# A change to a kernel

A Trainium2 kernel in raw Bass. Each change is traced through the code before it is run; then its result is given, and at the end why.

## The inputs

From the reference program:

~~~python
D_MODEL = 1024
BATCH = 1
SEQ = 1024
DEPTH = 1
DEC_BATCH = 8
DEC_SEQ = 1
PAST_LEN = 8192
PAGE_SIZE = 128
D_MIX = D_MODEL
CONV_CH = D_MIX // 2
GDN_HEADS = 4
GDN_HEAD_DIM = (D_MIX - CONV_CH) // GDN_HEADS
GDN_DIM = GDN_HEADS * GDN_HEAD_DIM
CONV_A_K = 3
CONV_QKV_K = 4
CHUNK = 64
N_META = 16
N_GROUPS = 4
EXPERTS_PER_GROUP = 8
N_EXPERTS = N_GROUPS * EXPERTS_PER_GROUP
TOP_K = 2
D_FF = 256
EPS = 1e-6
IN_SIZES = (CONV_CH, CONV_CH, CONV_CH, GDN_DIM, GDN_DIM, GDN_DIM, GDN_DIM, GDN_HEADS, GDN_HEADS)
N_IN = sum(IN_SIZES)
kernel_name = "hymba_conv_gdn_hmoe_step"
_drawn_inputs = setup_inputs
def setup_inputs(seed: int = 0) -> dict:
    key = jax.random.key(seed)
    ks = jax.random.split(key, 24)
    f32 = jnp.float32
    nrm = lambda k, shp, sc: jax.random.normal(k, shp, f32) * sc
    dt = jnp.exp(jax.random.uniform(ks[9], (DEPTH, GDN_HEADS), f32, math.log(1e-3), math.log(1e-1)))
    return {
        "x_prompt": nrm(ks[0], (BATCH, SEQ, D_MODEL), 1.0),
        "x_sample": nrm(ks[1], (DEC_BATCH, DEC_SEQ, D_MODEL), 1.0),
        "state_conv_a": nrm(ks[2], (DEPTH, DEC_BATCH, CONV_A_K - 1, CONV_CH), 1.0),
        "state_conv_qkv": nrm(ks[3], (DEPTH, DEC_BATCH, CONV_QKV_K - 1, 3 * GDN_DIM), 1.0),
        "state_ssm": nrm(ks[4], (DEPTH, DEC_BATCH, GDN_HEADS, GDN_HEAD_DIM, GDN_HEAD_DIM), 0.1),
        "meta_tokens": nrm(ks[5], (N_META, D_MODEL), 1.0),
        "norm_mix": 1.0 + nrm(ks[6], (DEPTH, D_MODEL), 0.02),
        "w_in": nrm(ks[7], (DEPTH, D_MODEL, N_IN), D_MODEL ** -0.5),
        "conv_a_w": nrm(ks[8], (DEPTH, CONV_A_K, CONV_CH), CONV_A_K ** -0.5),
        "conv_qkv_w": nrm(ks[10], (DEPTH, CONV_QKV_K, 3 * GDN_DIM), CONV_QKV_K ** -0.5),
        "a_log": jnp.log(jax.random.uniform(ks[11], (DEPTH, GDN_HEADS), f32, 1.0, 16.0)),
        "dt_bias": dt + jnp.log(-jnp.expm1(-dt)),
        "o_norm": 1.0 + nrm(ks[12], (DEPTH, GDN_HEAD_DIM), 0.02),
        "w_out": nrm(ks[13], (DEPTH, D_MIX, D_MODEL), D_MIX ** -0.5),
        "norm_ffn": 1.0 + nrm(ks[14], (DEPTH, D_MODEL), 0.02),
        "router_group_w": nrm(ks[15], (DEPTH, D_MODEL, N_GROUPS), D_MODEL ** -0.5),
        "router_group_b": nrm(ks[16], (DEPTH, N_GROUPS), 0.01),
        "router_expert_w": nrm(ks[17], (DEPTH, D_MODEL, N_EXPERTS), D_MODEL ** -0.5),
        "router_expert_b": nrm(ks[18], (DEPTH, N_EXPERTS), 0.01),
        "w_gate": nrm(ks[19], (DEPTH, N_EXPERTS, D_MODEL, D_FF), D_MODEL ** -0.5),
        "w_up": nrm(ks[20], (DEPTH, N_EXPERTS, D_MODEL, D_FF), D_MODEL ** -0.5),
        "w_down": nrm(ks[21], (DEPTH, N_EXPERTS, D_FF, D_MODEL), D_FF ** -0.5),
        "norm_final": 1.0 + nrm(ks[22], (D_MODEL,), 0.02),
    }
def setup_inputs(seed=0):
    import zlib
    import numpy as np
    out = dict(_drawn_inputs(seed))
    spreads = {}
    factors = {'o_norm': 3.777,
     'norm_ffn': 3.079,
     'router_group_b': 4.957,
     'router_expert_b': 4.272,
     'norm_final': 2.784}
    for name, (base, spread) in spreads.items():
        noise = np.random.default_rng([zlib.crc32(name.encode()), seed]).standard_normal(out[name].shape)
        drawn = base * np.exp(spread * noise) if base else spread * noise
        out[name] = __import__('jax').numpy.asarray(drawn.astype(out[name].dtype))
    for name, factor in factors.items():
        out[name] = (out[name] * factor).astype(out[name].dtype)
    return out
~~~

## The kernel

This version passes the check below. Parts that the changes do not touch are left out, as marked.

~~~python
import math
import concourse.bass as bass
from concourse import mybir
F32 = mybir.dt.float32
F32R = mybir.dt.float32r
I32 = mybir.dt.int32
U32 = mybir.dt.uint32
ALU = mybir.AluOpType
ACT = mybir.ActivationFunctionType
AX = mybir.AxisListType
P = 128
D = 1024
KD = D // P
SEQ, META, SAMPLES = 1024, 16, 8
PROMPT = SEQ + META
TOK = PROMPT + SAMPLES
ZC = 350
# ... lines 18 to 25 left out
KA, KQ = 3, 4
NBLK = 28
GRP, EPG, NE = 4, 8, 32
FF = 256
KF = FF // P
C = 128
# ... lines 32 to 36 left out
RLEN = 3 + PROMPT + SAMPLES * KQ
# ... lines 38 to 47 left out
        self.at = self.base
        self.count = 0
    def place(self, name, shape, dt=F32, at=None):
        size = 4
        for s in shape[1:]:
            size *= s
        where = self.at if at is None else at
        t = self.nc.alloc_sbuf_tensor_at(name, shape, dt, offset=where)
        assert where + size <= self.end, (name, where + size - self.end)
        self.next = (where + size + 31) // 32 * 32
        if at is None:
            self.at = self.next
        return t
# ... lines 61 to 64 left out
def later(i):
    return not isinstance(i, int) or i > 0
SPENT = (("x_in0", 48), ("x_in1", 48), ("x_in2", 48), ("norm_in", 16), ("ab_in", 16), ("w_landed0", 160),
# ... lines 68 to 83 left out
        self.sem, self.n, self.k = sem, n, k
    def at(self, done):
        return self.n * (done - 1) + self.k + 1
class Again:
    def __init__(self, sem, ended):
        self.sem, self.ended = sem, ended
    def at(self, value):
        return self.ended + value
# ... lines 92 to 104 left out
    def again_pair(self, name, n=2):
        return [self.again(f"{name}{k}") for k in range(n)]
    def rounds(self, name, n):
        return [Step(self(name), n, k) for k in range(n)]
    def pair(self, name, n=2):
        return [self(f"{name}{k}") for k in range(n)]
# ... lines 111 to 116 left out
    io = Shared()
    io.x, io.w_in, io.w_ab, io.conv_a, io.conv_q, io.hist_a, io.hist_q = x, w_in, w_ab, conv_a, conv_q, hist_a, hist_q
    io.ssm, io.a_log, io.dt_bias, io.o_norm, io.norm_mix, io.norm_ffn = ssm, a_log, dt_bias, o_norm, norm_mix, norm_ffn
    io.norm_ffn_t = norm_ffn_t
    io.norm_final, io.w_out, io.r_w, io.r_b, io.w_gate, io.w_up, io.w_down = (
        norm_final, w_out, r_w, r_b, w_gate, w_up, w_down)
    io.y, io.new_hist, io.new_ssm_prompt, io.new_ssm_sample = y, new_hist, new_ssm_prompt, new_ssm_sample
    b.psum = nc.alloc_psum_tensor("psum", [P, 8, 512], F32)
    b.h2_dram = nc.dram_tensor("h2_rows", (TOK, D), F32, kind="Internal").ap()
    b.ye = nc.dram_tensor("expert_rows", (2 * TOK, D), F32, kind="Internal").ap()
    b.ident = m.place("ident", [P, P])
    b.upto = m.place("upto", [P, P])
    b.before = m.place("before", [P, P])
# ... lines 130 to 153 left out
    m.at = (m.at + 63) // 64 * 64
    b.R1 = m.at
    front = front_parts(nc, m, s, b, io)
    layout(m, b)
    sample = sample_parts(nc, m, s, b, io)
# ... lines 159 to 162 left out
def bank4(ps, bank, m, n):
    return ps[0:m, bank, :].rearrange("p (h n) -> p h n", h=4)[:, :, 0:n]
# ... lines 165 to 168 left out
SB = 39
# ... lines 170 to 189 left out
    def step(ins):
        nonlocal n
        n += 1
        ins.then_inc(done, 1)
        pool.wait_ge(done, n)
    sel = nc.gpsimd.affine_select
    step(nc.gpsimd.memset(b.ident[:, :], 0.0))
    step(sel(out=b.ident[:, :], in_=b.ident[:, :], compare_op=ALU.not_equal, fill=1.0, base=0,
             pattern=[[-1, P]], channel_multiplier=1))
# ... lines 199 to 209 left out
    step(sel(out=b.upto[:, :], in_=b.upto[:, :], compare_op=ALU.is_ge, fill=0.0, base=0,
             pattern=[[1, P]], channel_multiplier=-1))
    step(sel(out=b.before[:, :], in_=b.before[:, :], compare_op=ALU.is_gt, fill=0.0, base=0,
             pattern=[[1, P]], channel_multiplier=-1))
    step(sel(out=b.negmask[:, :], in_=b.negmask[:, :], compare_op=ALU.is_ge, fill=NEG, base=0,
             pattern=[[1, P]], channel_multiplier=-1))
    step(sel(out=b.offmask[:, :, :], in_=b.offmask[:, :, :], compare_op=ALU.is_ge, fill=0.0, base=-SB,
             pattern=[[-SB, NS], [0, SB]], channel_multiplier=1))
    step(sel(out=b.valid[:, 8:9], in_=b.valid[:, 8:9], compare_op=ALU.is_gt, fill=0.0, base=LAST,
             pattern=[[0, 1]], channel_multiplier=-1))
    step(sel(out=b.real[:, :], in_=b.real[:, :], compare_op=ALU.is_gt, fill=0.0, base=LEN8,
             pattern=[[0, 1]], channel_multiplier=-1))
# ... lines 222 to 224 left out
def front_parts(nc, m, s, b, io):
    ps = b.psum
# ... lines 227 to 236 left out
    m.at = b.R1
# ... lines 238 to 242 left out
        at = m.at
# ... lines 244 to 246 left out
    raw = [m.place(f"raw{k}", [P, RLEN]) for k in two]
    b.acc_at = m.at
    acc = [m.place(f"acc{k}", [P, RLEN]) for k in range(3)]
    b.th_at = m.at
    th = [m.place(f"th{k}", [P, RLEN]) for k in two]
# ... lines 252 to 269 left out
    m.at = (m.at + 63) // 64 * 64
# ... lines 271 to 277 left out
    m.at = pool_a
# ... lines 279 to 291 left out
    m.at = max(m.at, end_a)
    m.at = (m.at + 63) // 64 * 64
    b.pool_b = pool_b = m.at
    ck, dt, at, er, nb = [], [], [], [], []
# ... lines 296 to 303 left out
    m.at = pool_i
# ... lines 305 to 309 left out
    m.at = pool_b
# ... lines 311 to 321 left out
    turned, hi_ok, lo_ok, wab_hi, wab_lo = s("turned"), s("hi_ok"), s("lo_ok"), s("wab_hi"), s("wab_lo")
    w_landed, wh_ok, wl_ok = s.pair("w_landed", 3), s("wh_ok"), s("wl_ok")
# ... lines 324 to 336 left out
    inv_ok, xt_ok, x_out = s("inv_ok"), s("xt_ok"), s("x_out")
# ... lines 338 to 362 left out
    b.wo, b.th = wo, th[1]
# ... lines 364 to 507 left out
        parts = make_constants(pool, nc, s, b)
# ... lines 509 to 533 left out
        def split(t):
            n = rows(t)
            for q in two:
                act.wait_ge(turned, 2 * t + q + 1)
                a_(hh[:, 4 * q:4 * q + 4, t * P:t * P + n], bank4(ps, turn_bank(t) + q, P, n),
                   ACT.Copy).then_inc(hi_ok, 1)
# ... lines 540 to 979 left out
    def tensor(pe):
        mm, tp = nc.tensor.matmul, nc.tensor.transpose
        def turn(t):
            n = rows(t)
            pe.wait_ge(normed, t + 1)
            if t >= 2:
                pe.wait_ge(lo_ok, 2 * (t - 2) + 2)
            for q in two:
                for j in range(4):
                    kk = 4 * q + j
                    ins = tp(ps[:, turn_bank(t) + q, j * P:j * P + n], hb[t % 2][0:n, kk * P:kk * P + P],
                             b.ident[0:n, 0:n])
                ins.then_inc(turned, 1)
# ... lines 993 to 1127 left out
        for k in range(4, len(UNITS)):
            unit(k)
            if k == 4:
                pe.wait_ge(ab_copied, 1)
                pe.wait_ge(scaled, 1)
                for t in range(10):
                    lo, n = (t * CH, length(t)) if t < NC else (PROMPT, SAMPLES)
# ... lines 1135 to 1171 left out
    b.C = b.B + 3 * small
    b.D = b.w_at + 4 * small - KD * small
    b.E = (b.acc_at + 4 * RLEN + 63) // 64 * 64 - 4 * small
    b.G = b.D + 2 * 24576
    b.J = b.inv_at + 2 * 4 * (KD - 1) * 256
    b.K = b.pool_a
    b.K1 = b.K + 4 * SAMPLES * H * P
    b.K2 = b.K1 + 3 * small
    b.L = b.pool_b
    assert b.C + 1664 <= b.D and b.D + KD * small <= b.E and b.E + 6 * small <= b.th_at and b.J + 1664 <= b.os_at
def sample_parts(nc, m, s, b, io):
    ps = b.psum
# ... lines 1184 to 1187 left out
    m.at = b.K2 + 2 * 768
# ... lines 1189 to 1198 left out
    pe1, pe2, pe3, pe4, scaled, mult = (s("s_vals"), s("s_products"), s("s_norms"), s("s_rows"), s("s_scaled"),
                                        s.pair("s_outer"))
# ... lines 1201 to 1209 left out
        def step(ins):
            n[0] += 1
            ins.then_inc(v, 1)
            dve.wait_ge(v, n[0])
# ... lines 1214 to 1220 left out
    def stored(eng):
        eng.wait_ge(s.again("s_state_out").sem, s.again("s_state_out").at(16))
    def spreads(dve):
        step = stepper(dve)
# ... lines 1225 to 1230 left out
        step = stepper(dve)
# ... lines 1232 to 1242 left out
        step = stepper(dve)
# ... lines 1244 to 1251 left out
        step = stepper(dve)
# ... lines 1253 to 1268 left out
    def scale(pool):
# ... lines 1270 to 1275 left out
    def norm(act):
        act.wait_ge(pe3, 1)
        nc.scalar.activation(rs[:, 0, :, :].rearrange("p b h -> p (b h)"), ps[:, 5, 0:SH], ACT.Ln,
                             scale=1.0 / P, bias=b.eps[:, :]).then_inc(a, 1)
        act.wait_ge(a, 1)
        nc.scalar.activation(rs[:, 1, :, :], rs[:, 0, :, :], ACT.Exp, scale=-0.5).then_inc(a, 1)
    def multiply_a(act):
        for k in range(HALF_S):
            act.wait_ge(pe4, k + 1)
            for h in range(H):
                ins = nc.scalar.activation(outer[:, k, h, :], ps[:, BANKS[k], h * P:h * P + P], ACT.Copy,
                                           scale=b.smp[:, H + h, k:k + 1])
# ... lines 1288 to 1327 left out
    f.load, f.store, f.stored, f.spreads, f.first = load, store, stored, spreads, first
    f.second, f.third = second, third
    f.y_ready, f.add, f.scale, f.norm, f.multiply_a, f.multiply_v = y_ready, add, scale, norm, multiply_a, multiply_v
# ... lines 1331 to 1337 left out
def route_parts(nc, m, s, b, io, sample):
    ps = b.psum
# ... lines 1340 to 1347 left out
    m.at = b.B
    xt = [m.place(f"xt{k}", [P, D]) for k in range(2)]
# ... lines 1350 to 1354 left out
    m.at = b.K1
# ... lines 1356 to 1358 left out
    m.at = b.J
# ... lines 1360 to 1362 left out
    m.at = (b.th_at + 63) // 64 * 64
# ... lines 1364 to 1374 left out
        r[name] = m.place("r_" + name, [P, k])
    one = m.place("r_one", [P, 8])
# ... lines 1377 to 1383 stand in the diff
    cmp_ = m.place("r_cmp", [P, 2 * T, NE])
    nov, incl, first, zero = (m.place("r_" + name, [P, NE]) for name in ("nov", "incl", "first", "zero"))
# ... lines 1386 to 1389 left out
    b.he_at = m.at
# ... lines 1391 to 1394 left out
    prod, turned, turned_c, logits, lg_ok, h2_out = (s("out_prod"), s("x1_turned"), s("x1_copied"), s("logits"),
                                                     s("lg_ok"), s.pair("h2_out"))
    y_hi_ok, y_lo_ok, w_hi_ok, w_lo_ok, rwf_ok = (s("y_hi_ok"), s("y_lo_ok"), s("wo_hi_ok"), s("wo_lo_ok"),
                                                  s("rwf_ok"))
    iota, vr, exped = s("r_iota"), s("r_vec"), s("r_exp")
# ... lines 1400 to 1407 stand in the diff
    def rows(t):
        return P if t < 8 else LAST
    def h2_stored(eng):
        eng.wait_ge(h2_out[0], 16 * 5)
        eng.wait_ge(h2_out[1], 16 * 4)
# ... lines 1413 to 1434 left out
    def sync(sp):
# ... lines 1436 to 1440 left out
        sp.dma_start(xt[1][:, :], io.x[P:2 * P, :]).then_inc(x_in[1], 16)
# ... lines 1442 to 1445 left out
        for t in range(1, T):
            n = rows(t)
            if t >= 2:
                sp.wait_ge(x1_ok, t - 1)
                sp.dma_start(xt[t % 2][0:n, :], io.x[t * P:t * P + n, :]).then_inc(x_in[t % 2], 16)
            if t == 3:
                load_pair(sp, 3)
            if t >= 1:
                k = rows(t - 1)
                sp.wait_ge(h2_ok, t)
# ... lines 1456 to 1473 stand in the diff
        kw = dict(allow_small_or_imprecise_dtypes=True)
        it(iw[:, :], pattern=[[-1, 8]], base=8, channel_multiplier=0, **kw)
        it(ib[:, :], pattern=[[1, OV]], base=1, channel_multiplier=0, **kw)
        it(ic[:, :], pattern=[[1, C]], base=0, channel_multiplier=0, **kw)
        it(thr[:, :], pattern=[[C, PARTS - 1]], base=C, channel_multiplier=0, **kw)
        for k in range(2):
            it(vals[:, 0, k, :], pattern=[[-P, T]], base=NOWHERE, channel_multiplier=-1, **kw)
            it(vals[:, 1, k, :], pattern=[[-P, T]], base=NOWHERE - k * TOK, channel_multiplier=-1, **kw)
# ... lines 1482 to 1493 stand in the diff
        def copy_turned(t):
            n = rows(t)
            for g in range(2):
                act.wait_ge(turned, 2 * t + g + 1)
                if t >= 1:
                    act.wait_ge(logits, t)
                a_(xtt[:, 4 * g:4 * g + 4, 0:n], bank4(ps, 4 + g, P, n), ACT.Copy).then_inc(turned_c, 1)
# ... lines 1501 to 1557 left out
        def step(ins):
            count[0] += 1
            ins.then_inc(vr, 1)
            dve.wait_ge(vr, count[0])
# ... lines 1562 to 1585 left out
        step = stepper(dve)
# ... lines 1587 to 1631 left out
        def place(t):
            dve.wait_ge(pos_ok, t + 1)
            tt(tmp2[:, :, :], o12[:, :, t, :], bc1(ps[:, 6, 0:NE], 2), ALU.mult).then_inc(rank_ok, 1)
            dve.wait_ge(rank_ok, t + 1)
            step(red(rank[:, :, t], tmp2[:, :, :], AX.X, ALU.add))
            if t >= 1:
                dve.wait_ge(tabled, t)
            tt(in_slot[:, :, :], bc(rank[:, :, t], C), bc1(ic[:, :], 2), ALU.is_equal).then_inc(slot_ok, 1)
# ... lines 1640 to 1682 left out
        count[0], vr = 0, s.again("r_vec_extra")
        def step(ins):
            count[0] += 1
            ins.then_inc(vr.sem, 1)
            dve.wait_ge(vr.sem, vr.at(count[0]))
# ... lines 1688 to 1719 left out
        def step(ins):
            count[0] += 1
            ins.then_inc(vr.sem, 1)
            dve.wait_ge(vr.sem, vr.at(count[0]))
# ... lines 1724 to 1728 left out
    def tensor(pe):
        mm = nc.tensor.matmul
        def turn(t):
            n = rows(t)
            pe.wait_ge(x1_ok, t + 1)
            if t >= 1:
                pe.wait_ge(turned_c, 2 * t)
                pe.wait_ge(lg_ok, t)
            for g in range(2):
                for k in range(4):
                    kk = 4 * g + k
                    ins = nc.tensor.transpose(ps[:, 4 + g, k * P:k * P + n], b.x1[0:n, t, kk * P:kk * P + P],
                                              b.ident[0:n, 0:n])
                ins.then_inc(turned, 1)
# ... lines 1743 to 1842 left out
def gather(pool, b, k, e, done=None):
    pool.indirect_dma_start(b.xg[k][:, :], None, b.h2_dram,
                            bass.IndirectOffsetOnAxis(ap=b.slot_rows[:, 0, e:e + 1].bitcast(U32), axis=0),
# ... lines 1846 to 1901 stand in the diff
        pool.wait_ge(q.outb_ok.sem, q.outb_ok.at(n + 1))
        pool.indirect_dma_start(b.ye, bass.IndirectOffsetOnAxis(ap=b.slot_rows[:, 1, e:e + 1].bitcast(U32), axis=0),
                                out[p][:, :], None, bounds_check=2 * TOK - 1, oob_is_err=False
                                ).then_inc(q.scattered.sem, 16)
    def turn(pe, q, k):
        for g in range(2):
            for j in range(4):
                kk = 4 * g + j
# ... lines 1910 to 1970 stand in the diff
        pe.wait_ge(he_lo_ok[x.p].sem, he_lo_ok[x.p].at(x.n))
# ... lines 1972 to 1978 stand in the diff
                                           start=(f == 0 and i == 0), stop=(f == KF - 1 and i == 2))
        ins.then_inc(x.q.down_ok.sem, 1)
    def weight(e):
        return b.slot_w[:, bass.ds(e, 1)]
    def weigh_a(act, q, p, n, e):
        act.wait_ge(q.down_ok.sem, q.down_ok.at(n + 1))
        if later(n):
            act.wait_ge(q.scattered.sem, q.scattered.at(16 * n))
        nc.scalar.activation(out[p][:, 0:512], ps[0:C, 4 + 2 * p, :], ACT.Copy, scale=weight(e)
                             ).then_inc(q.outa_ok.sem, 1)
    def weigh_b(dve, q, p, n, e):
        dve.wait_ge(q.down_ok.sem, q.down_ok.at(n + 1))
        if later(n):
            dve.wait_ge(q.scattered.sem, q.scattered.at(16 * n))
        nc.vector.tensor_scalar(out[p][:, 512:D], ps[0:C, 5 + 2 * p, :], weight(e), None, ALU.mult
# ... lines 1994 to 2022 stand in the diff
            body(0)
        with eng.Fori(1, OV // 2) as n:
            with eng.If_lt(eng.to_reg(2 * n), count):
                body(n)
        return count
    def all_scattered(eng, count):
        for p in range(2):
            eng.wait_ge(main[p].scattered.sem, main[p].scattered.at(16 * (NE // 2)))
        for n in range(OV // 2):
# ... lines 2032 to 2039 stand in the diff
        @block.sync
        def _(sp):
# ... lines 2042 to 2059 stand in the diff
            final.weights(sp)
            final.loads(sp)
            sp.wait_ge(b.state_out, 16)
            sp.wait_ge(b.hist_out, 16)
            sample.stored(sp)
        @block.gpsimd
# ... lines 2066 to 2085 stand in the diff
                if n + 1 < OV // 2:
# ... lines 2087 to 2093 stand in the diff
                    for p in range(2):
                        pool.wait_ge(more[p].scattered.sem, more[p].scattered.at(16 * (n + 1)))
        @block.scalar
# ... lines 2097 to 2111 stand in the diff
                        act.wait_ge(main[p].gu_ok.sem, main[p].gu_ok.at(NE // 2))
# ... lines 2113 to 2118 stand in the diff
                    weigh_a(act, more[p], p, n, NE + 2 * n + p)
            act.wait_ge(b.ove_ok.sem, b.ove_ok.at(1))
            act.wait_ge(b.extra_ok.sem, b.extra_ok.at(1))
            count = further(act, body)
# ... lines 2123 to 2125 left out
        def _(dve):
            front.vector(dve)
# ... lines 2128 to 2142 stand in the diff
                for p in range(2):
                    swiglu(dve, more[p], p, n)
                for p in range(2):
                    if not later(n):
                        dve.wait_ge(main[p].scattered.sem, main[p].scattered.at(16 * (NE // 2)))
                    weigh_b(dve, more[p], p, n, NE + 2 * n + p)
            further(dve, body)
# ... lines 2150 to 2180 stand in the diff
                    pe.wait_ge(more_gathered[p].sem, more_gathered[p].at(16 * (n + 1)))
                    if p == 1:
# ... lines 2183 to 2197 stand in the diff
def final_parts(nc, m, s, b, io):
    m.at = b.D
    y0 = [m.place(f"y0_{t}", [P, D]) for t in range(TILES)]
    y1 = [m.place(f"y1_{t}", [P, D]) for t in range(TILES)]
# ... lines 2202 to 2205 left out
    ps = b.psum
# ... lines 2207 to 2250 left out
    def scales(dve):
        dve.wait_ge(w_in.sem, w_in.at(16))
        def scale(t):
# ... lines 2254 to 2296 left out
def laid_out(inputs):
# ... lines 2298 to 2301 left out
    blocks = w_in[:, :NBLK * P].reshape(KD, P, NBLK, P)
# ... lines 2303 to 2356 left out
~~~

## The check

Each version is built for the chip and then run in the instruction-level simulator with its race detector on. The run must end, and the outputs must be finite and agree with the reference within bounds. A version can fail by a data race, a semaphore race, a deadlock, NaN or inf, wrong values, a read of memory that it has not written, or a refusal by the build. The simulator fills memory that was never written with NaN and refuses most reads of bytes that still belong to an earlier tile.

## Change 1, to the kernel above

~~~diff
--- before.py
+++ after.py
@@ -1377,7 +1377,7 @@
     mg, ms, m1, m2, d, sg, ed, den = (one[:, k:k + 1] for k in range(8))
     lx = m.place("r_lx", [P, GRP, EPG])
     assert m.at <= b.th_at + 4 * RLEN
-    b.xg = [m.place(f"xg{k}", [C, D], at=at) for k, at in enumerate((b.L + 24576, b.L + 28672, b.G, b.G + 4096))]
+    b.xg = [m.place(f"xg{k}", [C, D], at=at) for k, at in enumerate((b.L + 24576, b.L + 28672, b.G))]
     m.at = (b.th_at + 4 * RLEN + 63) // 64 * 64
     in_slot2 = m.place("r_in_slot2", [P, 2 * T, C])
     spread2 = m.place("r_spread2", [P, 2 * T, 3, OV])
@@ -1400,8 +1400,8 @@
     os_ok, cum_ok, pos_ok, rank_ok, slot_ok, tabled, total_ok = (
         s("r_os"), s("r_cum"), s("r_pos"), s("r_rank"), s("r_slot"), s("r_tabled"), s("r_total"))
     b.rows_ok, b.w_ok = s("r_rows_ok"), s("r_w_ok")
-    b.w_landed = s.pair("expert_w", 4)
-    b.gathered = s.pair("e_gathered", 4)
+    b.gu_landed, b.d_landed = s.pair("expert_gu", SLOTS), s.pair("expert_d", SLOTS)
+    b.gathered = s.pair("e_gathered", SLOTS)
     b.slots = expert_slots(m, b)
     b.yt_in = s.pair("yt_in", 3)
     count = [0]
@@ -1456,18 +1456,17 @@
                 sp.dma_start(b.h2_dram[(t - 1) * P:(t - 1) * P + k, :], h2[(t - 1) % 2][0:k, :]
                              ).then_inc(h2_out[(t - 1) % 2], 16)
         sp.wait_ge(prod, T)
-        load_expert(sp, b, io, 0, 0)
-        load_expert(sp, b, io, 1, 1, parts=(0, 1))
+        load_gate_up(sp, b, io, 0, 0)
+        load_down(sp, b, io, 0, 0)
+        load_gate_up(sp, b, io, 1, 1)
     def sync_more(sp):
         for k in range(2):
             sp.wait_ge(b.gathered[k], 16)
-        load_expert(sp, b, io, 1, 1, parts=(2,))
+        load_down(sp, b, io, 1, 1)
         sample.wait_added(sp)
-        load_expert(sp, b, io, 2, 2)
         sample.store(sp)
-        sample.stored(sp)
-        h2_stored(sp)
-        load_expert(sp, b, io, 3, 3)
+        load_gate_up(sp, b, io, 2, 2)
+        load_down(sp, b, io, 2, 2)
     def gpsimd(pool):
         pool.wait_ge(b.ya_out[0], 16 * 2)
         it = nc.gpsimd.iota
@@ -1482,12 +1481,12 @@
         nc.gpsimd.memset(cum[0][:, :], 0.0).then_inc(iota, 1)
         sample.scale(pool)
         pool.wait_ge(prod, T)
-        for k in range(4):
+        for k in range(SLOTS):
             nc.gpsimd.memset(b.xg[k][:, :], 0.0).then_inc(iota, 1)
-        pool.wait_ge(iota, 5)
+        pool.wait_ge(iota, SLOTS + 1)
         h2_stored(pool)
         pool.wait_ge(b.rows_ok, 1)
-        for k in range(4):
+        for k in range(SLOTS):
             gather(pool, b, k, k)
     def scalar(act):
         a_ = nc.scalar.activation
@@ -1846,56 +1845,74 @@
                             bounds_check=TOK - 1, oob_is_err=False).then_inc(b.gathered[k] if done is None else done, 16)
 def expert_slots(m, b):
     slots = []
-    for k, at in enumerate((b.D, b.D + 24576, b.L, b.K)):
-        slots.append((m.place(f"wg{k}", [P, KD, FF], at=at), m.place(f"wu{k}", [P, KD, FF], at=at + 8192),
-                      m.place(f"wd{k}", [P, KF, D], at=at + 16384)))
+    for k, at in enumerate((b.D, b.D + 24576, b.L)):
+        slots.append((m.place(f"wgu{k}", [P, 2, KD, FF], at=at), m.place(f"wgu_lo{k}", [P, 2, KD, FF], F32R, at=at),
+                      m.place(f"wd{k}", [P, KF, D], at=at + 16384),
+                      m.place(f"wd_lo{k}", [P, KF, D], F32R, at=at + 16384)))
     return slots
-def load_expert(eng, b, io, e, k, sem=None, parts=(0, 1, 2)):
-    wg, wu, wd = b.slots[k]
-    sem = b.w_landed[k] if sem is None else sem
+def load_gate_up(eng, b, io, e, k, sem=None):
+    wgu = b.slots[k][0]
+    sem = b.gu_landed[k] if sem is None else sem
     e1 = bass.ds(e, 1)
-    if 0 in parts:
-        eng.dma_start(wg[:, :, :], io.w_gate[e1].rearrange("a (p k) f -> (a p) k f", k=KD)).then_inc(sem, 16)
-    if 1 in parts:
-        eng.dma_start(wu[:, :, :], io.w_up[e1].rearrange("a (p k) f -> (a p) k f", k=KD)).then_inc(sem, 16)
-    if 2 in parts:
-        eng.dma_start(wd[:, :, :], io.w_down[e1].rearrange("a (f p) d -> (a p) f d", p=P)).then_inc(sem, 16)
+    eng.dma_start(wgu[:, 0, :, :], io.w_gate[e1].rearrange("a (p k) f -> (a p) k f", k=KD)).then_inc(sem, 16)
+    eng.dma_start(wgu[:, 1, :, :], io.w_up[e1].rearrange("a (p k) f -> (a p) k f", k=KD)).then_inc(sem, 16)
+def load_down(eng, b, io, e, k, sem=None):
+    wd = b.slots[k][2]
+    sem = b.d_landed[k] if sem is None else sem
+    eng.dma_start(wd[:, :, :], io.w_down[bass.ds(e, 1)].rearrange("a (f p) d -> (a p) f d", p=P)).then_inc(sem, 16)
+SLOTS = 3
+KH = 3
+KP = 2 * KH
+PLAIN = 2
 class StepSems:
     def __init__(self, q):
         self.turned, self.xt_ok, self.gu_ok, self.tanh_ok = q["turned"], q["xt_ok"], q["gu_ok"], q["tanh_ok"]
         self.ge_ok, self.he_ok, self.down_ok = q["ge_ok"], q["he_ok"], q["down_ok"]
+        self.he_turned, self.he_copied = q["he_turned"], q["he_copied"]
         self.outa_ok, self.outb_ok, self.scattered = q["outa_ok"], q["outb_ok"], q["scattered"]
 def expert_stage(nc, m, s, b, io, front, sample, route):
     ps = b.psum
     xg = b.xg
-    m.at = b.K + 24576
-    xt = [m.place(f"xgt{k}", [P, KD, C]) for k in range(2)]
+    m.at = b.K
+    w_hi = [[m.place(f"wgu_hi{p}{h}", [P, 2, KH, FF], F32R) for h in range(2)] for p in range(2)]
+    xt_f, xt_hi, xt_rest = [], [], []
+    for p in range(2):
+        at = m.at
+        xt_f.append(m.place(f"xgt{p}", [P, KD, C]))
+        xt_hi.append(m.place(f"xgt_hi{p}", [P, KP, C], F32R, at=at))
+        xt_rest.append(m.place(f"xgt_rest{p}", [P, KD - KP, C], at=at + 4 * KP * C))
     assert m.at <= b.L
     m.at = b.B
     out = [m.place(f"out{k}", [C, D]) for k in range(2)]
-    th = [m.place(f"thx{k}", [P, KF, C]) for k in range(2)]
-    ge = [m.place(f"ge{k}", [P, KF, C]) for k in range(2)]
+    th = [m.place(f"thx{k}", [C, FF]) for k in range(2)]
+    ge = [m.place(f"ge{k}", [C, FF]) for k in range(2)]
     assert m.at <= b.C
-    m.at = b.he_at
-    he = [m.place(f"he{k}", [P, KF, C]) for k in range(2)]
-    m.at = (b.G + 8192 + 63) // 64 * 64
+    m.at = b.G + 4096
+    xt_lo = [m.place(f"xgt_lo{k}", [P, KP, C], F32R) for k in range(2)]
     he_hi = [m.place(f"he_hi{k}", [P, KF, C], F32R) for k in range(2)]
     he_lo = [m.place(f"he_lo{k}", [P, KF, C], F32R) for k in range(2)]
-    m.at = (b.th_at + 4 * RLEN + 63) // 64 * 64
     wd_hi = [m.place(f"wd_hi{k}", [P, KF, D], F32R) for k in range(2)]
     assert m.at <= b.he_at
-    wd_lo = [m.place(f"wd_lo{k}", [P, KF, D], F32R, at=at + 16384)
-             for k, at in enumerate((b.D, b.D + 24576, b.L, b.K))]
-    names = "turned xt_ok gu_ok tanh_ok ge_ok he_ok down_ok outa_ok outb_ok scattered".split()
+    m.at = b.he_at
+    he = [m.place(f"he{k}", [C, FF]) for k in range(2)]
+    he_t = [m.place(f"he_t{k}", [P, KF, C]) for k in range(2)]
+    names = "turned xt_ok gu_ok tanh_ok ge_ok he_ok he_turned he_copied down_ok outa_ok outb_ok scattered".split()
     q = {n: s.again_pair("e_" + n) for n in names[:-1]}
     q["scattered"] = [Again(s(f"e_scattered{p}"), 0) for p in range(2)]
     gathered = b.gathered
     main = [StepSems({n: q[n][p] for n in names}) for p in range(2)]
-    qm = {n: s.again_pair("v_" + n) for n in names[:-1]}
+    blocks = NE // 2
+    final_count = dict(turned=blocks, xt_ok=2 * blocks, gu_ok=blocks, tanh_ok=blocks, ge_ok=blocks, he_ok=blocks,
+                       he_turned=blocks, he_copied=1, down_ok=blocks, outa_ok=blocks, outb_ok=blocks)
+    qm = {n: [Again(q[n][p].sem, q[n][p].ended + final_count[n]) for p in range(2)] for n in names[:-1]}
     qm["scattered"] = [Again(s(f"v_scattered{p}"), 0) for p in range(2)]
     more = [StepSems({n: qm[n][p] for n in names}) for p in range(2)]
     more_w, more_gathered = s.again_pair("v_w"), [Again(s(f"v_gathered{p}"), 0) for p in range(2)]
-    wd_hi_ok, wd_lo_ok, he_hi_ok, he_lo_ok = (s.again_pair("e_" + n) for n in ("wd_hi", "wd_lo", "he_hi", "he_lo"))
+    more_k = (NE % SLOTS, (NE + 1) % SLOTS)
+    wd_hi_ok, wd_lo_ok, he_hi_ok, he_lo_ok, xt_lo_ok = (
+        s.again_pair("e_" + n) for n in ("wd_hi", "wd_lo", "he_hi", "he_lo", "xt_lo"))
+    w_hi_ok = [s.again_pair(f"e_wgu_hi{h}") for h in range(2)]
+    w_lo_ok = [s.again_pair(f"e_wgu_lo{h}") for h in range(2)]
     b.ove_ok, b.extra_ok = s.again("r_ove_ok"), s.again("r_extra_ok")
     def scatter(pool, q, p, n, e):
         pool.wait_ge(q.outa_ok.sem, q.outa_ok.at(n + 1))
@@ -1910,61 +1927,108 @@
                 ins = nc.tensor.transpose(ps[:, 2 + g, j * P:j * P + C], xg[k][:, kk:kk + KD * (P - 1) + 1:KD],
                                           b.ident[0:C, 0:C])
         ins.then_inc(q.turned.sem, 1)
+    def rows_turned(lo, n):
+        return ps[:, 2:4, :].rearrange("p g n -> p (g n)")[:, lo * C:(lo + n) * C].rearrange("p (k c) -> p k c", c=C)
     def copy_turned(act, q, p, n):
         act.wait_ge(q.turned.sem, q.turned.at(n + 1))
         if later(n):
             act.wait_ge(q.gu_ok.sem, q.gu_ok.at(n))
         for g in range(2):
-            nc.scalar.activation(xt[p][:, 4 * g:4 * g + 4, :], bank4(ps, 2 + g, P, C), ACT.Copy
+            nc.scalar.activation(xt_f[p][:, 4 * g:4 * g + 4, :], rows_turned(4 * g, 4), ACT.Copy
                                  ).then_inc(q.xt_ok.sem, 1)
+    def turned_high(act, x):
+        act.wait_ge(x.q.turned.sem, x.q.turned.at(x.n + 1))
+        act.wait_ge(x.q.gu_ok.sem, x.q.gu_ok.at(x.n))
+        nc.scalar.activation(xt_hi[x.p][:, :, :], rows_turned(0, KP), ACT.Copy).then_inc(x.q.xt_ok.sem, 1)
+        nc.scalar.activation(xt_rest[x.p][:, :, :], rows_turned(KP, KD - KP), ACT.Copy).then_inc(x.q.xt_ok.sem, 1)
+    def turned_low(dve, x):
+        dve.wait_ge(x.q.xt_ok.sem, x.q.xt_ok.at(2 * x.n + 2))
+        nc.vector.tensor_tensor(xt_lo[x.p][:, :, :], rows_turned(0, KP), xt_hi[x.p][:, :, :].bitcast(F32), ALU.subtract
+                                ).then_inc(xt_lo_ok[x.p].sem, 1)
+    def half_of(w, h):
+        return w[:, :, KH * h:KH * h + KH, :]
+    def gate_up_high(act, x, h):
+        if h == 0:
+            act.wait_ge(b.gu_landed[x.k], 32 * (x.r + 1))
+            act.wait_ge(x.q.gu_ok.sem, x.q.gu_ok.at(x.n))
+        nc.scalar.activation(w_hi[x.p][h][:, :, :, :], half_of(b.slots[x.k][0], h), ACT.Copy
+                             ).then_inc(w_hi_ok[h][x.p].sem, 1)
+    def gate_up_low(dve, x, h):
+        dve.wait_ge(w_hi_ok[h][x.p].sem, w_hi_ok[h][x.p].at(x.n))
+        nc.vector.tensor_tensor(half_of(b.slots[x.k][1], h), half_of(b.slots[x.k][0], h),
+                                w_hi[x.p][h][:, :, :, :].bitcast(F32), ALU.subtract).then_inc(w_lo_ok[h][x.p].sem, 1)
+    def gate_up_bank(p):
+        return ps[0:C, p, :].rearrange("c (g f) -> c g f", g=2)
     def gate_up(pe, q, p, n, k):
         pe.wait_ge(q.xt_ok.sem, q.xt_ok.at(2 * n + 2))
-        for g in range(2):
-            for f in range(KF):
-                o = (g * KF + f) * P
-                for kk in range(KD):
-                    ins = nc.tensor.matmul(ps[:, p, o:o + C], b.slots[k][g][:, kk, f * P:f * P + P],
-                                           xt[p][:, kk, :], start=(kk == 0), stop=(kk == KD - 1))
+        for kk in range(KD):
+            ins = nc.tensor.matmul(gate_up_bank(p), xt_f[p][:, kk, :], b.slots[k][0][:, :, kk, :],
+                                   start=(kk == 0), stop=(kk == KD - 1))
         ins.then_inc(q.gu_ok.sem, 1)
+    def gate_up_in_parts(pe, x):
+        pe.wait_ge(x.q.xt_ok.sem, x.q.xt_ok.at(2 * x.n + 2))
+        pe.wait_ge(xt_lo_ok[x.p].sem, xt_lo_ok[x.p].at(x.n))
+        raw, low = b.slots[x.k][0], b.slots[x.k][1]
+        hi_x, lo_x = xt_hi[x.p], xt_lo[x.p]
+        for h in range(2):
+            pe.wait_ge(w_lo_ok[h][x.p].sem, w_lo_ok[h][x.p].at(x.n))
+            for j in range(KH):
+                kk = KH * h + j
+                hi_w, lo_w = w_hi[x.p][h][:, :, j, :], low[:, :, kk, :]
+                for i, (a, w) in enumerate(((hi_x, hi_w), (hi_x, lo_w), (lo_x, hi_w))):
+                    ins = nc.tensor.matmul(gate_up_bank(x.p), a[:, kk, :], w, start=(kk == 0 and i == 0),
+                                           stop=(kk == KP - 1 and i == 2))
+            if h == 0:
+                for kk in range(KP, KD):
+                    nc.tensor.matmul(gate_up_bank(x.p), xt_rest[x.p][:, kk - KP, :], raw[:, :, kk, :],
+                                     start=False, stop=False)
+        ins.then_inc(x.q.gu_ok.sem, 1)
     def tanh(act, q, p, n):
         act.wait_ge(q.gu_ok.sem, q.gu_ok.at(n + 1))
-        nc.scalar.activation(th[p][:, :, :], bank4(ps, p, P, C)[:, 0:KF], ACT.Tanh, scale=0.5).then_inc(q.tanh_ok.sem, 1)
+        nc.scalar.activation(th[p][:, :], ps[0:C, p, 0:FF], ACT.Tanh, scale=0.5).then_inc(q.tanh_ok.sem, 1)
     def swiglu(dve, q, p, n):
         dve.wait_ge(q.tanh_ok.sem, q.tanh_ok.at(n + 1))
-        g = bank4(ps, p, P, C)
-        nc.vector.scalar_tensor_tensor(ge[p][:, :, :], th[p][:, :, :], 1.0, g[:, 0:KF], ALU.add, ALU.mult
+        nc.vector.scalar_tensor_tensor(ge[p][:, :], th[p][:, :], 1.0, ps[0:C, p, 0:FF], ALU.add, ALU.mult
                                        ).then_inc(q.ge_ok.sem, 1)
         dve.wait_ge(q.ge_ok.sem, q.ge_ok.at(n + 1))
-        nc.vector.scalar_tensor_tensor(he[p][:, :, :], ge[p][:, :, :], 0.5, g[:, KF:2 * KF], ALU.mult, ALU.mult
+        nc.vector.scalar_tensor_tensor(he[p][:, :], ge[p][:, :], 0.5, ps[0:C, p, FF:2 * FF], ALU.mult, ALU.mult
                                        ).then_inc(q.he_ok.sem, 1)
+    def gated_turned(p):
+        return ps[:, p, 0:KF * C].rearrange("p (f c) -> p f c", f=KF)
+    def turn_gated(pe, q, p, n):
+        pe.wait_ge(q.he_ok.sem, q.he_ok.at(n + 1))
+        for f in range(KF):
+            ins = nc.tensor.transpose(ps[:, p, f * C:f * C + C], he[p][:, f * P:f * P + P], b.ident[0:C, 0:C])
+        ins.then_inc(q.he_turned.sem, 1)
+    def copy_gated(act, q, p, n):
+        act.wait_ge(q.he_turned.sem, q.he_turned.at(n + 1))
+        nc.scalar.activation(he_t[p][:, :, :], gated_turned(p), ACT.Copy).then_inc(q.he_copied.sem, 1)
     def down(pe, q, p, n, k):
-        pe.wait_ge(q.he_ok.sem, q.he_ok.at(n + 1))
+        pe.wait_ge(q.he_copied.sem, q.he_copied.at(n + 1))
         if later(n):
             pe.wait_ge(q.outa_ok.sem, q.outa_ok.at(n))
             pe.wait_ge(q.outb_ok.sem, q.outb_ok.at(n))
         for c in range(2):
             for f in range(KF):
-                ins = nc.tensor.matmul(ps[0:C, 4 + 2 * p + c, :], he[p][:, f, :],
+                ins = nc.tensor.matmul(ps[0:C, 4 + 2 * p + c, :], he_t[p][:, f, :],
                                        b.slots[k][2][:, f, c * 512:c * 512 + 512], start=(f == 0), stop=(f == KF - 1))
         ins.then_inc(q.down_ok.sem, 1)
-    def in_parts(x):
-        return not isinstance(x.e, int) or x.e >= 2
     def down_weight_high(act, x):
-        act.wait_ge(b.w_landed[x.k], 48 * (x.r + 1))
+        act.wait_ge(b.d_landed[x.k], 16 * (x.r + 1))
         act.wait_ge(x.q.down_ok.sem, x.q.down_ok.at(x.n))
-        if isinstance(x.e, int) and x.e < 4:
+        if x.j < 4:
             act.wait_ge(b.extra_ok.sem, b.extra_ok.at(1))
         nc.scalar.activation(wd_hi[x.p][:, :, :], b.slots[x.k][2][:, :, :], ACT.Copy).then_inc(wd_hi_ok[x.p].sem, 1)
     def down_weight_low(dve, x):
         dve.wait_ge(wd_hi_ok[x.p].sem, wd_hi_ok[x.p].at(x.n))
-        nc.vector.tensor_tensor(wd_lo[x.k][:, :, :], b.slots[x.k][2][:, :, :], wd_hi[x.p][:, :, :].bitcast(F32),
+        nc.vector.tensor_tensor(b.slots[x.k][3][:, :, :], b.slots[x.k][2][:, :, :], wd_hi[x.p][:, :, :].bitcast(F32),
                                 ALU.subtract).then_inc(wd_lo_ok[x.p].sem, 1)
-    def he_high(act, x):
-        act.wait_ge(x.q.he_ok.sem, x.q.he_ok.at(x.n + 1))
-        nc.scalar.activation(he_hi[x.p][:, :, :], he[x.p][:, :, :], ACT.Copy).then_inc(he_hi_ok[x.p].sem, 1)
-    def he_low(dve, x):
+    def gated_high(act, x):
+        act.wait_ge(x.q.he_turned.sem, x.q.he_turned.at(x.n + 1))
+        nc.scalar.activation(he_hi[x.p][:, :, :], gated_turned(x.p), ACT.Copy).then_inc(he_hi_ok[x.p].sem, 1)
+    def gated_low(dve, x):
         dve.wait_ge(he_hi_ok[x.p].sem, he_hi_ok[x.p].at(x.n))
-        nc.vector.tensor_tensor(he_lo[x.p][:, :, :], he[x.p][:, :, :], he_hi[x.p][:, :, :].bitcast(F32),
+        nc.vector.tensor_tensor(he_lo[x.p][:, :, :], gated_turned(x.p), he_hi[x.p][:, :, :].bitcast(F32),
                                 ALU.subtract).then_inc(he_lo_ok[x.p].sem, 1)
     def down_in_parts(pe, x):
         pe.wait_ge(wd_lo_ok[x.p].sem, wd_lo_ok[x.p].at(x.n))
@@ -1972,7 +2036,7 @@
         pe.wait_ge(x.q.outa_ok.sem, x.q.outa_ok.at(x.n))
         pe.wait_ge(x.q.outb_ok.sem, x.q.outb_ok.at(x.n))
         for f in range(KF):
-            parts = ((he_hi, wd_hi[x.p]), (he_hi, wd_lo[x.k]), (he_lo, wd_hi[x.p]))
+            parts = ((he_hi, wd_hi[x.p]), (he_hi, b.slots[x.k][3]), (he_lo, wd_hi[x.p]))
             for i, (h, w) in enumerate(parts):
                 for c in range(2):
                     ins = nc.tensor.matmul(ps[0:C, 4 + 2 * x.p + c, :], h[x.p][:, f, :], w[:, f, c * 512:c * 512 + 512],
@@ -1994,29 +2058,27 @@
                                 ).then_inc(q.outb_ok.sem, 1)
     def block_of(j, i=0):
         x = Shared()
-        x.e, x.p, x.n, x.k, x.r, x.q = 4 * i + j, j % 2, 2 * i + j // 2, j % 4, i + j // 4, main[j % 2]
-        x.last, x.last_n = main[1 - j % 2], 2 * i + (j + 1) // 2
+        x.j, x.e, x.p, x.n, x.k, x.r, x.q = j, 6 * i + j, j % 2, 3 * i + j // 2, j % 3, 2 * i + j // 3, main[j % 2]
+        x.last, x.last_n, x.parts = main[1 - j % 2], 3 * i + (j + 1) // 2, j >= PLAIN
         return x
-    def staggered(eng, front, mid, back):
+    def staggered(front, half, mid, back, loop):
+        def step(j, i=0):
+            if j + 2 < NE:
+                front(block_of(j + 2, i))
+            half(block_of(j, i))
+            if j + 1 < NE:
+                mid(block_of(j + 1, i), block_of(j + 2, i) if j + 2 < NE else None)
+            back(block_of(j, i), block_of(j + 2, i) if j + 2 < NE else None)
         front(block_of(0))
-        mid(block_of(0))
+        mid(block_of(0), None)
         front(block_of(1))
-        for j in range(4):
-            front(block_of(j + 2))
-            mid(block_of(j + 1))
-            back(block_of(j))
-        with eng.Fori(1, 7) as i:
-            for j in range(4):
-                front(block_of(j + 2, i))
-                mid(block_of(j + 1, i))
-                back(block_of(j, i))
-        for e in (30, 31):
-            front(block_of(e))
-            mid(block_of(e - 1))
-            back(block_of(e - 2))
-        mid(block_of(31))
-        back(block_of(30))
-        back(block_of(31))
+        for j in range(2):
+            step(j)
+        with loop(0, 4) as i:
+            for j in range(2, 8):
+                step(j, i)
+        for j in range(26, NE):
+            step(j)
     def further(eng, body):
         count = eng.to_reg(eng.value_load(b.ove[0:1, OV:OV + 1], min_val=0, max_val=OV))
         with eng.If_lt(eng.to_reg(0), count):
@@ -2032,8 +2094,6 @@
             with eng.If_lt(eng.to_reg(2 * n), count):
                 for p in range(2):
                     eng.wait_ge(more[p].scattered.sem, more[p].scattered.at(16 * (n + 1)))
-    def nothing(x):
-        pass
     final = final_parts(nc, m, s, b, io)
     stages = front
     with nc.Block() as block:
@@ -2042,18 +2102,36 @@
             front.sync(sp)
             route.sync(sp)
             route.sync_more(sp)
-            with sp.Fori(0, 7) as i:
-                for k in range(4):
-                    sp.wait_ge(main[k % 2].down_ok.sem, main[k % 2].down_ok.at(2 * i + k // 2 + 1))
-                    load_expert(sp, b, io, 4 * i + 4 + k, k)
+            def next_gate_up(j, i=0):
+                x = block_of(j, i)
+                sp.wait_ge(x.q.gu_ok.sem, x.q.gu_ok.at(x.n + 1))
+                load_gate_up(sp, b, io, x.e + SLOTS, x.k)
+            def next_down(j, i=0):
+                x = block_of(j, i)
+                sp.wait_ge(x.q.down_ok.sem, x.q.down_ok.at(x.n + 1))
+                load_down(sp, b, io, x.e + SLOTS, x.k)
+            next_gate_up(0)
+            for j in range(2):
+                next_gate_up(j + 1)
+                next_down(j)
+            with sp.Fori(0, 4) as i:
+                for j in range(2, 8):
+                    next_gate_up(j + 1, i)
+                    next_down(j, i)
+            for j in range(26, NE - SLOTS):
+                if j + 1 < NE - SLOTS:
+                    next_gate_up(j + 1)
+                next_down(j)
             def body(n):
                 for p in range(2):
                     if later(n):
                         sp.wait_ge(more[p].down_ok.sem, more[p].down_ok.at(n))
                     else:
-                        sp.wait_ge(main[p].down_ok.sem, main[p].down_ok.at(NE // 2 - 1))
+                        x = block_of(NE + p - SLOTS)
+                        sp.wait_ge(x.q.down_ok.sem, x.q.down_ok.at(x.n + 1))
                     e = sp.value_load(b.ove[0:1, bass.ds(2 * n + p, 1)], min_val=0, max_val=NE - 1)
-                    load_expert(sp, b, io, e, p, more_w[p].sem)
+                    load_gate_up(sp, b, io, e, more_k[p], more_w[p].sem)
+                    load_down(sp, b, io, e, more_k[p], more_w[p].sem)
             sp.wait_ge(b.ove_ok.sem, b.ove_ok.at(1))
             count = further(sp, body)
             all_scattered(sp, count)
@@ -2066,20 +2144,22 @@
         def _(pool):
             front.gpsimd(pool)
             route.gpsimd(pool)
-            for e in range(NE):
-                x = block_of(e)
-                if e == NE - 4:
+            for e in range(NE + 1):
+                if e == NE - SLOTS:
                     pool.wait_ge(b.ove_ok.sem, b.ove_ok.at(1))
                     pool.wait_ge(b.extra_ok.sem, b.extra_ok.at(1))
                     count = pool.to_reg(pool.value_load(b.ove[0:1, OV:OV + 1], min_val=0, max_val=OV))
-                if e < NE - 2:
+                if e < NE - 1:
+                    x = block_of(e)
                     pool.wait_ge(x.q.turned.sem, x.q.turned.at(x.n + 1))
-                if e + 4 < NE:
-                    gather(pool, b, x.k, e + 4)
-                elif e < NE - 2:
-                    with pool.If_lt(pool.to_reg(0), count):
-                        gather(pool, b, x.k, e + 4, more_gathered[x.k].sem)
-                scatter(pool, x.q, x.p, x.n, e)
+                    if e + SLOTS < NE:
+                        gather(pool, b, x.k, e + SLOTS)
+                    else:
+                        with pool.If_lt(pool.to_reg(0), count):
+                            gather(pool, b, x.k, e + SLOTS, more_gathered[e + SLOTS - NE].sem)
+                if e >= 1:
+                    x = block_of(e - 1)
+                    scatter(pool, x.q, x.p, x.n, e - 1)
             for p in range(2):
                 pool.wait_ge(main[p].scattered.sem, main[p].scattered.at(16 * (NE // 2)))
             for n in range(OV // 2):
@@ -2087,7 +2167,7 @@
                     with pool.If_lt(pool.to_reg(2 * n + 2), count):
                         for p in range(2):
                             pool.wait_ge(more[p].turned.sem, more[p].turned.at(n + 1))
-                            gather(pool, b, p, NE + 2 * n + 2 + p, more_gathered[p].sem)
+                            gather(pool, b, more_k[p], NE + 2 * n + 2 + p, more_gathered[p].sem)
                 with pool.If_lt(pool.to_reg(2 * n), count):
                     for p in range(2):
                         scatter(pool, more[p], p, n, NE + 2 * n + p)
@@ -2097,15 +2177,32 @@
         def _(act):
             front.scalar(act)
             route.scalar(act)
-            def back(x):
+            def front_(x):
+                if x.parts:
+                    turned_high(act, x)
+                else:
+                    copy_turned(act, x.q, x.p, x.n)
+            def half(x):
+                if x.parts:
+                    gated_high(act, x)
+                else:
+                    copy_gated(act, x.q, x.p, x.n)
+            def mid(x, y):
+                if x.j == 1:
+                    tanh(act, x.q, x.p, x.n)
+                    sample.stored(act)
+                    gate_up_high(act, y, 0)
+                else:
+                    if y is not None:
+                        gate_up_high(act, y, 0)
+                    if x.parts:
+                        down_weight_high(act, x)
+                    tanh(act, x.q, x.p, x.n)
+                if y is not None:
+                    gate_up_high(act, y, 1)
+            def back(x, y):
                 weigh_a(act, x.q, x.p, x.n, x.e)
-            def mid(x):
-                if in_parts(x):
-                    down_weight_high(act, x)
-                tanh(act, x.q, x.p, x.n)
-                if in_parts(x):
-                    he_high(act, x)
-            staggered(act, lambda x: copy_turned(act, x.q, x.p, x.n), mid, back)
+            staggered(front_, half, mid, back, act.Fori)
             def body(n):
                 for p in range(2):
                     if not later(n):
@@ -2113,6 +2210,8 @@
                     copy_turned(act, more[p], p, n)
                 for p in range(2):
                     tanh(act, more[p], p, n)
+                for p in range(2):
+                    copy_gated(act, more[p], p, n)
                 for p in range(2):
                     if not later(n):
                         act.wait_ge(main[p].scattered.sem, main[p].scattered.at(16 * (NE // 2)))
@@ -2128,15 +2227,26 @@
             route.vector(dve)
             sample.add(dve)
             route.vector_extra(dve)
-            def mid(x):
-                if in_parts(x):
+            def front_(x):
+                if x.parts:
+                    turned_low(dve, x)
+            def half(x):
+                if x.parts:
+                    gated_low(dve, x)
+            def mid(x, y):
+                if y is not None and x.j != 1:
+                    gate_up_low(dve, y, 0)
+                if x.parts:
                     down_weight_low(dve, x)
                 swiglu(dve, x.q, x.p, x.n)
-                if in_parts(x):
-                    he_low(dve, x)
-                if isinstance(x.e, int) and x.e == 1:
+                if x.j == 1:
                     route.vector_tables(dve)
-            staggered(dve, nothing, mid, lambda x: weigh_b(dve, x.q, x.p, x.n, x.e))
+                    gate_up_low(dve, y, 0)
+            def back(x, y):
+                weigh_b(dve, x.q, x.p, x.n, x.e)
+                if y is not None:
+                    gate_up_low(dve, y, 1)
+            staggered(front_, half, mid, back, dve.Fori)
             dve.wait_ge(b.ove_ok.sem, b.ove_ok.at(1))
             dve.wait_ge(b.extra_ok.sem, b.extra_ok.at(1))
             def body(n):
@@ -2150,31 +2260,39 @@
             final.scales(dve)
         @block.tensor
         def _(pe):
-            def front(x):
+            def front_(x):
                 if later(x.last_n):
                     pe.wait_ge(x.last.xt_ok.sem, x.last.xt_ok.at(2 * x.last_n))
+                if x.j > PLAIN:
+                    pe.wait_ge(xt_lo_ok[1 - x.p].sem, xt_lo_ok[1 - x.p].at(x.last_n - 1))
                 pe.wait_ge(gathered[x.k], 16 * (x.r + 1))
                 turn(pe, x.q, x.k)
-                if isinstance(x.e, int) and x.e == 0:
+                if x.j == 0:
                     route.idle_products(pe, 4)
                     route.totals(pe)
-            def mid(x):
-                if not later(x.e):
+            def half(x):
+                turn_gated(pe, x.q, x.p, x.n)
+            def mid(x, y):
+                if x.j == 0:
                     sample.multiplied(pe)
-                pe.wait_ge(b.w_landed[x.k], 48 * (x.r + 1))
-                gate_up(pe, x.q, x.p, x.n, x.k)
-                if isinstance(x.e, int) and x.e == 1:
+                pe.wait_ge(b.gu_landed[x.k], 32 * (x.r + 1))
+                if x.parts:
+                    gate_up_in_parts(pe, x)
+                else:
+                    gate_up(pe, x.q, x.p, x.n, x.k)
+                if x.j == 1:
                     route.tensor_extra(pe)
-            def back(x):
-                if isinstance(x.e, int) and x.e == 1:
+            def back(x, y):
+                if x.j == 1:
                     pe.wait_ge(b.extra_ok.sem, b.extra_ok.at(1))
-                if in_parts(x):
+                if x.parts:
                     down_in_parts(pe, x)
                 else:
+                    pe.wait_ge(b.d_landed[x.k], 16 * (x.r + 1))
                     down(pe, x.q, x.p, x.n, x.k)
             stages.tensor(pe)
             route.tensor(pe)
-            staggered(pe, front, mid, back)
+            staggered(front_, half, mid, back, pe.Fori)
             pe.wait_ge(b.ove_ok.sem, b.ove_ok.at(1))
             def body(n):
                 for p in range(2):
@@ -2183,15 +2301,17 @@
                         pe.wait_ge(more[0].xt_ok.sem, more[0].xt_ok.at(2 * n + 2))
                     elif later(n):
                         pe.wait_ge(more[1].xt_ok.sem, more[1].xt_ok.at(2 * n))
-                    turn(pe, more[p], p)
+                    turn(pe, more[p], more_k[p])
                 for p in range(2):
                     pe.wait_ge(more_w[p].sem, more_w[p].at(48 * (n + 1)))
-                    gate_up(pe, more[p], p, n, p)
+                    gate_up(pe, more[p], p, n, more_k[p])
+                for p in range(2):
+                    turn_gated(pe, more[p], p, n)
                 for p in range(2):
                     if not later(n):
                         pe.wait_ge(main[p].outa_ok.sem, main[p].outa_ok.at(NE // 2))
                         pe.wait_ge(main[p].outb_ok.sem, main[p].outb_ok.at(NE // 2))
-                    down(pe, more[p], p, n, p)
+                    down(pe, more[p], p, n, more_k[p])
             further(pe, body)
             final.sums(pe)
 SUMMED = (0, 2, 4, 6)
~~~

### Trace

1. The diff, in order.
 - `b.xg` goes from four tiles to three (L+24576, L+28672, G).
 - `w_landed` becomes `gu_landed` and `d_landed`, three each. `gathered` shrinks to three.
 - `route.sync` and `sync_more`: loads are split by part, slot 3 goes, and sp's waits for `sample.stored` and `h2_stored` go with it.
 - `gpsimd`: three memsets, and `iota` is waited at 4.
 - `expert_slots`: gate and up become one `wgu` tile, with F32R aliases `wgu_lo` and `wd_lo`.
 - `expert_stage`: `w_hi` and `xt_*` sit at K; `xt_lo`, `he_*` and `wd_hi` sit from G+4096; `he_t` is new; `more` reuses main's semaphores.
 - gate/up is turned round (tokens on partitions), split into F32R parts, and the gated rows are transposed back.
 - `block_of`, `staggered`, sp's reloads, pool's loop and the overflow bodies are rewritten for three slots.

2. Indices. e = 6i+j, p = j%2, n = 3i+j//2, k = j%3, r = 2i+j//3. For e=8 (i=1, j=2): n=4, k=2, r=2, as 8//2, 8%3 and 8//3 give. The loop runs i=0..3, j=2..7, so steps 2..25; steps 0, 1 and 26..31 are static, with i=0 and j=e. The `x.j == 0` and `x.j == 1` tests are met only in static steps. `x.j < 4` is met again in later trips by j=3, where `extra_ok.at(1)` is already reached.

3. sp reloads. `next_gate_up(0)`, then (1), down(0), (2), down(1). The loop does gate/up of 3..26 and down of 2..25; the tail does gate/up 27 and 28 and down 26, 27, 28. Each adds SLOTS, so blocks 3..31 are loaded once. Two DMAs share `gu_landed`, and PE waits 32*(r+1). The next pair on that slot follows `gu_ok`, which follows that wait.

4. Can the engines block each other? First trips: PE runs front0, mid0, front1, then front2, half0, mid1, back0. half0 needs `he_ok` of block 0, which DVE's mid(0) gives. ACT's front2 needs `turned` 2 and `gu_ok.at(1)`, both earlier on PE. ACT's mid(1) needs gate/up 1, the stored state and `gu_landed[2]` at 32, which sp issues after `sample.store`. ACT's back(0) needs down(0); PE reaches it after `tensor_extra`, which pairs with DVE's `vector_tables`, itself after swiglu(1). Block 2's `gate_up_low` h=0 comes after the tables, and h=1 after weigh_b(0). PE wants both only in step 1.

5. Middle trip, step j. ACT's mid(j+1) has `gate_up_high(j+2,0)` waiting for `gu_ok.at(n)`, that is gate/up j, from step j-1. `down_weight_high(j+1)` needs down(j-1), from step j-1, and a load issued after down(j-2). DVE's back(j) needs down(j), which needs `wd_lo` from the preceding mid and `he_lo` from half(j). Every wait points backwards. At the last trip step 31 has no front or mid, and half(31) and back(31) have their producers in step 30.

6. Pool. e=0 gathers 3, e=1 gathers 4 then scatters 0; e=29 and e=30 gather 32 and 33 into slots 2 and 0, and e=32 scatters 31. `more_k` = (32%3, 33%3) = (2, 0), and sp waits for blocks 29 and 30, whose slots are 2 and 0. These agree.

7. Is bank p shared safely? `turn_gated` overwrites the gate columns after `he_ok`, which follows both swiglu reads and tanh. `gated_high` (ACT) and `gated_low` (DVE) are ordered by `he_hi_ok`. The next gate/up in bank p is mid(j+2), after back(j), which waits for `he_lo_ok`; in plain blocks `he_copied` does this.

8. Banks 2 and 3. `turned_low` waits `xt_ok.at(2n+2)`, so both ACT reads are over when DVE reads. Turn j waits xt_ok of j-1 and, for j>2, `xt_lo_ok[1-p].at(last_n - 1)`. For j=3, last_n=2, so value 1, block 2's increment. For the first overflow turn, `gate_up_in_parts(31)` on PE had already waited `xt_lo_ok`. Each `turned_low` takes one PSUM and one SBUF input.

9. Accumulation. Block 2: start at kk=0, i=0; plain kk 6 and 7 add with start=False after the first half; stop at kk=5, i=2. All write the same 512 columns and only the first has start=True, so nothing clears a partial. Stationary 128×128 and moving 2×256 fit one bank. The dropped product is low times low only.

10. In-place low parts. `gate_up_low` writes the rows it reads, after `w_hi_ok`, so ACT has read the raw rows. Rows 6 and 7 stay raw for the F32 matmuls. `w_hi` reuse is held by `gu_ok.at(n)` at h=0, and h=1 follows on ACT.

11. K region. `w_hi` takes 4×6144 = 24576 bytes, so `xt_f` stays at K+24576 and ends at K+32768. The sample state and route tiles lived there, and sp's guarding waits are gone. ACT calls `sample.stored(act)` before block 2's first `w_hi`. For h2, ACT has passed `turned` 2, which needed `gathered[2]`, issued by pool after `h2_stored`. Both are covered.

12. G region. xt_lo is G+4096..10240, he_hi and he_lo to 14336, wd_hi to 30720. Does `xt_lo[0]` (ending G+7168), written before the tables, hit route tiles at th_at? The printed `assert` gives D+8·small ≤ E and E+6·small ≤ th_at. With small = 4096, as 3·small holding the 12288 bytes at B suggests, th_at ≥ D+57344 = G+8192. So it lies below them, in the old fourth gather tile's bytes. `xt_lo[1]` is first written in step 1, after `vector_tables` on DVE. `he_hi` and `wd_hi` first come after `extra_ok`.

13. Space. `assert m.at <= b.he_at` needs he_at ≥ G+30720. The old `wd_hi` assert needed th_at+4320+16384, about G+29000 at least, so the exact margin hangs on left-out lines. `he` and `he_t` now take 4096 bytes from he_at where 2048 stood; what follows there is left out.

14. Semaphores. Main counts per p: xt_ok 32, he_copied 1 (blocks 0 and 1 only), the others 16, matching `final_count`. Reused-semaphore names fall in number. `iota` ends at 4 rather than 5; whether that value is recorded in the left-out spent list is not shown.

15. Forecast: no printed line yields a fault. The riskiest new access is block 2's `w_hi` write over the sample state, closed by `sample.stored(act)`. The leftover doubt is the layout near he_at and the hidden semaphore list. A pass is expected.

Verdict before the run: it passes the check (chance of passing: 75 in 100).

### Result

The version passed the check. It also gave the right result on a Trainium2 chip.

## Why change 1 passed

A near version failed with a data race:

~~~text
PsumBankConflict: PSUM bank conflict (core 0): DVE READ(psum) and the earlier Activation READ(psum) both use PSUM bank 3, partitions 0-31, and nothing orders them: the earlier instruction is Activation instruction #517 and engine DVE is only synchronized with Activation instructions through #516.
Prior Instruction I-2678 : ACT Activation out=[dt.float32@xgt_rest0_248_set:[[256, 128], [1, 256]]] in=[dt.float32@psum_set+1792:[[4096, 128], [1, 256]], 0, 1, 0] func=ActivationFunctionType.Copy  update:S[x_in2]++1
[cut]
~~~

From that version to this one:

~~~diff
--- before.py
+++ after.py
@@ -1943,5 +1943,5 @@
         nc.scalar.activation(xt_rest[x.p][:, :, :], rows_turned(KP, KD - KP), ACT.Copy).then_inc(x.q.xt_ok.sem, 1)
     def turned_low(dve, x):
-        dve.wait_ge(x.q.xt_ok.sem, x.q.xt_ok.at(2 * x.n + 1))
+        dve.wait_ge(x.q.xt_ok.sem, x.q.xt_ok.at(2 * x.n + 2))
         nc.vector.tensor_tensor(xt_lo[x.p][:, :, :], rows_turned(0, KP), xt_hi[x.p][:, :, :].bitcast(F32), ALU.subtract
                                 ).then_inc(xt_lo_ok[x.p].sem, 1)
~~~

The easiest break is `turned_low`, where DVE reads PSUM just after ACT. With `KP = 6`, `rows_turned(0, KP)` covers columns 0 to 767: all of bank 2 and columns 0 to 255 of bank 3. ACT's second copy reads columns 768 to 1023, the rest of bank 3. The columns differ, but the bank is shared. `turned_high` adds one to `xt_ok` per copy, so `xt_ok.at(2 * x.n + 2)` releases DVE only when both are complete.

The near version waited for `2 * x.n + 1`, the first copy alone. Its message names an ACT read writing `xgt_rest0` from `psum_set+1792`, which is 3·512 + 256, against a DVE read of bank 3, ordered only through #516 and not #517. The message cuts the DVE instruction, so `turned_low` is likely the reader; the differing line points to it.

The rule stands in the message and in the Trainium skill's PSUM page: two engines may not use one bank and quadrant at once, two reads at disjoint columns included. The page measured ScalarE against VectorE reads raising the collision error on trn2; no chip run of the near version is shown.

The trace in hindsight. The forecast was right. Step 8 decided it: it quotes `xt_ok.at(2n+2)` and concludes that both ACT reads are over, which is what the near version lacked. Step 15 ranks block 2's `w_hi` write as riskiest instead; that access is closed too.

Step 5's last clause is too strong: `back(31)` also needs `he_lo` from half(31) and down(31), both of step 31, though these waits still point backwards. Step 13's "about G+29000 at least" is a rounding: its own terms give 8192 + 4320 + 16384 = 28896. The conclusion that the margin cannot be formed stands.

Steps 11, 13 and 14 rested partly on left-out lines: which tiles lie in K, what follows `he_at`, and the spent list. The passing run settles the build assert for this version, and shows no fault from the recorded semaphore values and no race in K on the paths it took. The other counts agree on recounting: 32 for `xt_ok`, 24576 bytes for `w_hi`, G+30720 for the end of `wd_hi`.

To carry over. When one engine empties PSUM in several copies and a second engine then reads part of it, map each copy to banks and check that the wait counts every copy touching a shared bank, even those at other columns.
